# A change to a kernel

A Trainium2 kernel in raw Bass. Each change is traced through the code before it is run; then its result is given, and at the end why.

## The inputs

From the reference program:

~~~python
D_MODEL = 1024
BATCH = 1
SEQ = 1024
DEPTH = 1
N_META = 16
EPS = 1e-6
N_BRANCH = 4
POOL_WINDOWS = (2, 4, 8, 16)
POOL_GROUP = 64
POOL_W = POOL_GROUP * 4
MLA_HEADS = 8
QK_NOPE = 64
QK_ROPE = 32
V_DIM = 64
Q_RANK = 256
KV_RANK = 128
ROPE_THETA = 10000.0
MLA_W = MLA_HEADS * V_DIM
Q_BLOCK = 128
CONF_W = 256
CONF_K = 31
SC_W = 256
SC_K = 3
IN_SPLITS = (POOL_W, POOL_W,
             Q_RANK, KV_RANK, QK_ROPE, MLA_W,
             2 * CONF_W, CONF_W,
             3 * SC_W, SC_W,
             N_BRANCH * D_MODEL)
IN_W = sum(IN_SPLITS)
N_MEM = 256
D_MIX = D_MODEL
ML_HEADS = 4
ML_DH = D_MIX // 2 // ML_HEADS
ML_W = ML_HEADS * ML_DH
ML_CHUNK = 64
CONV_W = 4
FX_HEADS = 8
FX_DH = (D_MIX - ML_W) // FX_HEADS
FX_W = FX_HEADS * FX_DH
X_HEADS = 4
X_DH = D_MODEL // X_HEADS
D_FF = 4 * D_MODEL
IN_SIZES = (2 * ML_W, ML_W, ML_W, ML_HEADS, ML_HEADS, FX_W, FX_W, FX_W, FX_HEADS)
IN_COLS = 4 * ML_W + 2 * ML_HEADS + 3 * FX_W + FX_HEADS
def setup_inputs(seed=0):
    out = dict(first_inputs(seed))
    for name, value in second_inputs(seed + 1).items():
        if name != "x":
            out[name + "_2"] = value
    return out
def setup_inputs(seed=0):
    import zlib
    import numpy as np
    out = dict(_drawn_inputs(seed))
    spreads = {}
    factors = {'gate_bias': 8.0,
     'q_norm_g': 8.0,
     'kv_norm_g': 8.0,
     'conf_dw_b': 4.3,
     'conf_ln_g': 2.965,
     'conf_ln_b': 7.571,
     'ml_conv_b_2': 8.0,
     'ml_b_i_2': 64.0,
     'ml_b_f_2': 42.072,
     'fx_b_f_2': 34.928,
     'ln_x_2': 6.886,
     'ln_mem_2': 4.911}
    for name, (base, spread) in spreads.items():
        noise = np.random.default_rng([zlib.crc32(name.encode()), seed]).standard_normal(out[name].shape)
        drawn = base * np.exp(spread * noise) if base else spread * noise
        out[name] = __import__('jax').numpy.asarray(drawn.astype(out[name].dtype))
    for name, factor in factors.items():
        out[name] = (out[name] * factor).astype(out[name].dtype)
    return out
~~~

## The kernel

This version passes the check below. Parts that the changes do not touch are left out, as marked.

~~~python
from contextlib import ExitStack, contextmanager
import numpy as np
import concourse.bass as bass
from concourse import mybir
F32 = mybir.dt.float32
F32R = mybir.dt.float32r
ALU = mybir.AluOpType
ACT = mybir.ActivationFunctionType
AX = mybir.AxisListType
ds = bass.ds
P = 128
D = 1024
KT = D // P
S = 1024
ST = S // P
META = 16
L = META + S
HB = 512
# ... lines 19 to 44 left out
FIRST = {}
_n = 0
for _name, _it, _w in SEGMENTS:
    FIRST[_name] = _n
# ... lines 49 to 66 left out
        self.order, self.first = order, first
# ... lines 68 to 74 left out
        self.bank = banks
# ... lines 76 to 88 left out
TILES = (4, 5, 6, 7, 0, 1, 2, 3)
HALVES = {"w_o": 0, "ml_v": 2, "fx_v": 3, "w_out": 4, "w_xo": 6, "ffn": 8}
class Chain:
    def __init__(self, eng, sem):
        self.eng, self.sem, self.n, self.base = eng, sem, 0, 0
# ... lines 94 to 99 left out
        n0 = self.n
# ... lines 101 to 104 left out
def block_kernel(nc, x_d, meta_d, units_d, vecs_d, grows_d, consts_d, rope_d, poolw_d, mem_d, out_d):
# ... lines 106 to 109 left out
    x_t = x_d.rearrange("(t p) d -> p t d", p=P)
# ... lines 111 to 113 left out
    with ctx:
        def sb(name, shape, dt=F32):
            return ctx.enter_context(nc.sbuf_tensor(name, shape, dt))
        def sem(name):
            return ctx.enter_context(nc.semaphore(name))
        A_hi = sb("A_hi", [P, KT, L], F32R)
        A_lo = sb("A_lo", [P, KT, L], F32R)
# ... lines 121 to 124 left out
        ident, neg_future, neg_past, ones = (consts[:, j, :] for j in range(4))
        vecs = sb("vecs", [P, VCOLS])
        pool_w = sb("pool_w", [P, 2, P])
        stat = sb("stat", [P, 96])
# ... lines 129 to 144 left out
        def vec(name, j=0, rows=slice(0, P)):
            c = VEC[name] + j
            return vecs[rows, c:c + 1]
        X = xr("X", 0, [P, ST, D])
# ... lines 149 to 152 left out
        pre_t = norm_temps("pre", 0)
# ... lines 154 to 160 left out
        rope = ar("rope", 57472, [P, L])
# ... lines 162 to 165 left out
        mla_tmp = ar("mla_tmp", 79040, [P, S])
        mla_v = xr("mla_v", 0, [P, 9, P])
        mla_k = xr("mla_k", 4608, [P, 2, L])
        mla_p = xr("mla_p", 12928, [P, 2, L])
        mla_q = xr("mla_q", 21248, [P, 2, S])
        cq_raw = ar("cq_raw", 61632, [P, 2, S])
        ckv_raw = ar("ckv_raw", 70848, [P, L])
        cq_sq = ar("cq_sq", 0, [P, 2, S])
        ckv_sq = ar("ckv_sq", 8192, [P, L])
        diag = ar("diag", 12352, [P, ST, P])
        diag_meta = ar("diag_meta", 16448, [P, META])
# ... lines 177 to 203 left out
        ln1_t = norm_temps("ln1", 41216)
        ml_v = ar("ml_v", 0, [P, ST, 4, P + 1])
        rows = {nm: ar(f"row_{nm}", 16512 + 4096 * j, [P, S]) for j, nm in
# ... lines 207 to 234 left out
        ln2_t = norm_temps("ln2", 0)
        U_hi = ar("U_hi", 0, [P, KT, S], F32R)
        U_lo = ar("U_lo", 32768, [P, KT, S], F32R)
        relu = ar("relu", 65536, [P, 2, S])
        relu2 = ar("relu2", 73728, [P, S])
        lnf_t = norm_temps("lnf", 0)
        ps = ctx.enter_context(nc.psum_tensor("ps", [P, 8, HB], F32))
        def pair(k):
            return ps[:, 2 * k:2 * k + 2, :]
        w_landed = [sem("w_landed0"), sem("w_landed1")]
# ... lines 245 to 251 stand in the diff
        NORM = {"pre": (0, 0), "ln1": (9, 16), "lnmem": (17, 32), "lnx": (19, 48), "ln2": (27, 64)}
        STD = {"pre": 0, "ln1": 9, "lnmem": 17, "lnx": 19, "ln2": 20}
        NORM_END = {"pre": 9, "ln1": 17, "lnmem": 19, "lnx": 27, "ln2": 35}
        st_sq, st_col, st_std, st_diag, st_bc, cq_f, cq_h, cq_l = (sem(f"cq_{k}") for k in
            ("sq", "col", "std", "diag", "bc", "f", "h", "l"))
        kr_ready = sem("kr_ready")
        def asems(tag, more):
            return {k: sem(f"{tag}_{k}") for k in ("projA", "aux", "qk", "negmax", "p", "t", "pt", "pv", "o", "oT", "res",
                                                   "out") + more}
        s_mla, s_fx = asems("mla", ("proj", "projV", "hi")), asems("fx", ())
        cz, cln_f, cln_m, cln_sq, cln_col, cln_std, cln_diag, cln_bc, cln_n, cln_s, cln_f2, cln_hi, cln_lo = (
            sem(f"conf_{k}") for k in ("z", "conv", "mean", "sq", "col", "std", "diag", "bc", "norm", "silu", "prod", "hi", "lo"))
        g_sig, g_mul = sem("gate_sig"), sem("gate_mul")
        GATED = {"mla": 0, "conf": KT, "sc": 2 * KT, "pool": 3 * KT}
        sc_f, sc_h, sc_l = sem("sc_f"), sem("sc_h"), sem("sc_l")
        pl_p, pl_mm, pl_f, pl_h, pl_l = (sem(f"pool_{k}") for k in ("p", "mm", "f", "h", "l"))
        sp_hi, sp_lo = sem("split_hi"), sem("split_lo")
        SPLIT = {"m": 0, "mix": KT, "xo": 2 * KT}
        x_moved = sem("x_moved")
        y_sq, y_cp, y_std, post_g_in, x_new = sem("y_sq"), sem("y_cp"), sem("y_std"), sem("post_g_in"), sem("x_new")
        y_new = sem("y_new")
        sw = {k: sem(f"sweep_{k}") for k in ("ml_v", "fx_v", "w_out", "w_xo", "ffn")}
        bank_done = sem("bank_done")
        r_f, r_ln, r_u, r_m, r_tr, r_tc, r_em, rows_out = (sem(f"rows_{k}") for k in
            ("f", "ln", "u", "m", "tr", "tc", "em", "out"))
        ml = {k: sem(f"ml_{k}") for k in ("negm", "z", "conv", "qk", "sc", "mask", "decay", "pT", "num", "h1", "sq", "ss", "std",
                                          "h2", "hT", "out", "osig")}
        mem_in = sem("mem_in")
        xa = {k: sem(f"xa_{k}") for k in ("k", "v", "q", "sc", "nm", "p", "pn", "t", "pt", "vh", "o", "out")}
        ff = {k: sem(f"ff_{k}") for k in ("relu", "sq", "hi", "lo")}
        lf_std, lf_out, lf_st, lf_g = sem("lnf_std"), sem("lnf_out"), [sem("lnf_store0"), sem("lnf_store1")], sem("lnf_g")
        block = ctx.enter_context(nc.Block())
        @block.sync
        def _(sp):
            def load(n, slot, width, landed_from=None, n_static=None):
                sp.dma_start(w_raw[:, slot, 0:width], units_d[ds(n, 1), :, 0:width].rearrange("a p c -> (a p) c")
                             if not isinstance(n, int) else units_d[n, :, 0:width]).then_inc(w_landed[slot], 16)
            for name, iterations, widths in SEGMENTS:
                n0 = FIRST[name]
                if iterations == 1:
                    for u, width in enumerate(widths):
                        if n0 + u >= 2:
                            sp.wait_ge(w_lo_ready, n0 + u - 1)
                        load(n0 + u, (n0 + u) % 2, width)
                else:
                    with sp.Fori(0, iterations) as i:
                        for u, width in enumerate(widths):
                            sp.wait_ge(w_lo_ready, i * len(widths) + (n0 + u - 1))
# ... lines 300 to 306 left out
        def _(pool):
            def low(n, slot):
                pool.wait_ge(w_hi_ready, n + 1)
                nc.gpsimd.tensor_tensor(w_lo[:, slot, :], w_raw[:, slot, :], w_hi[:, slot, :].bitcast(F32),
                                        ALU.subtract).then_inc(w_lo_ready, 1)
# ... lines 312 to 319 left out
                    low(b - 1, 0)
            split = FIRST["ml_if"] + 2
            lows(0, split)
            for o, t in enumerate(TILES):
                pool.wait_ge(y_new, o + 1)
                nc.gpsimd.tensor_tensor(X[:, t, :], X[:, t, :], Y[:, t, :], ALU.add).then_inc(x_new, 1)
# ... lines 326 to 339 stand in the diff
            def unit(n, slot, k, meta_bank=None):
                pe.wait_ge(w_lo_ready, n + 1)
                outs = halves(k)
                if meta_bank is not None:
                    outs = outs + [(ps[:, meta_bank, 0:META], slice(0, META))]
                passes(outs, slot, 0, range(KT), P, A_hi, A_lo).then_inc(unit_done, 1)
            def transposes(src, out_of, count):
                last = None
                for j in range(count):
                    last = nc.tensor.transpose(out_of(j), src(j), ident)
                return last
            def norm(name, xn, tiles, pairs=(0, 1), free=None, between=None):
                s, (c0, _) = s_norm, NORM[name]
                for o in range(tiles):
                    if free is not None and o < 2:
                        free(o)
                    pe.wait_ge(s["xn"], c0 + o + 1)
                    if o >= 2:
                        pe.wait_ge(s["lo"], c0 + o - 1)
                    transposes(lambda j: xn[:, o % 2, j * P:(j + 1) * P],
# ... lines 360 to 367 stand in the diff
                    pe.wait_ge(s_norm["lo"], c0 + 4)
                    for u in range(units):
                        if o == 4:
# ... lines 371 to 383 stand in the diff
                for o, t in enumerate(tiles):
                    if kp == 0 and free is not None:
                        free(o)
                    tok = slice(off + t * P, off + (t + 1) * P)
                    for j in range(2):
                        k = 2 * kp + j
                        for q, (v, w) in enumerate(((hi, w_hi), (hi, w_lo), (lo, w_hi))):
                            last = nc.tensor.matmul(ps[:, bank + t, :], v[:, k, tok], w[:, slot, j * HB:(j + 1) * HB],
                                                    start=(k == 0 and q == 0), stop=(k == KT - 1 and q == 2))
# ... lines 393 to 437 stand in the diff
                    hh, qb, n, _, _ = steps.of(st)
                    head_ready(st)
                    prev = steps.before(st)
                    if prev is not None:
                        pe.wait_ge(s["p"], i * 16 + (prev + 1))
                    c = 0
                    while c < n:
                        w = min(HB, n - c)
                        last = nc.tensor.matmul(ps[:, steps.bank[st % ST] + c // HB, 0:w], q[0:rows, hh, qb * P:(qb + 1) * P],
                                                k[0:rows, hh, c:c + w], start=True, stop=True)
# ... lines 448 to 489 left out
            def turn_output(i, s, bank, o_sb):
                pe.wait_ge(s["o"], i * 2 + 2)
                for b in range(ST):
                    last = nc.tensor.transpose(ps[:, bank + b // 4, (b % 4) * P:(b % 4 + 1) * P], o_sb[:, b, :], ident)
                last.then_inc(s["oT"], 1)
            n0 = FIRST["mla_heads"]
            with pe.Fori(0, 4) as i:
                n = i * 2 + n0
                s = s_mla
                slot = n0 % 2
                pe.wait_ge(w_lo_ready, n + 1)
# ... lines 501 to 506 stand in the diff
                    out = ps[0:META, 7, 0:P] if b == 0 else ps[:, 5 + (b - 1) // 4, ((b - 1) % 4) * P:((b - 1) % 4 + 1) * P]
                    for q, (v, w) in enumerate(((ckv_hi, w_hi), (ckv_hi, w_lo), (ckv_lo, w_hi))):
                        last = nc.tensor.matmul(out, v[:, cols], w[:, slot, 640:768], start=(q == 0), stop=(q == 2))
                last.then_inc(s["proj"], 1)
                pe.wait_ge(s["res"], i + 1)
                passes([(ps[:, 0, :], slice(0, HB)), (ps[:, 1, :], slice(HB, S))],
                       slot, 256, range(2), P, cq_hi, cq_lo).then_inc(s["proj"], 1)
                pe.wait_ge(s["projV"], i * 2 + 1)
                pe.wait_ge(s["projA"], i * 6 + 3)
                passes([(ps[0:64, 3, :], slice(META, META + HB)), (ps[0:64, 4, :], slice(META + HB, L)),
                        (ps[0:64, 2, 0:META], slice(0, META))], slot, 512, [None], 64, ckv_hi, ckv_lo).then_inc(s["proj"], 1)
                passes([(ps[0:64, 5, :], slice(META, META + HB)), (ps[0:64, 6, :], slice(META + HB, L)),
# ... lines 519 to 524 stand in the diff
                          mla_p, mla_pT, 96, head_ready, lambda: pe.wait_ge(s["projA"], i * 6 + 6))
                pe.wait_ge(w_lo_ready, n + 2)
                passes([(ps[:, 5, :], slice(META, META + HB)), (ps[:, 6, :], slice(META + HB, L))],
                       (n0 + 1) % 2, 0, range(KT), P, A_hi, A_lo).then_inc(unit_done, 1)
                turn_output(i, s, 0, mla_o)
            pe.wait_ge(s_mla["res"], 5)
            n0 = FIRST["conf_in"]
            for u in range(6):
                if u in (2, 3):
                    pe.wait_ge(in_evac, 3 + u - 1)
# ... lines 535 to 537 left out
            pe.wait_ge(in_evac, 3 + 4)
            def gates(b, kts, hi, lo):
                n0 = FIRST[f"gates_{b}"]
                with pe.Fori(0, KT // 4) as i:
                    for h in range(2):
# ... lines 543 to 547 left out
                        pe.wait_ge(w_lo_ready, i * 6 + (n0 + u + 1))
# ... lines 549 to 551 left out
                        last.then_inc(unit_done, 1)
                pe.wait_ge(g_sig, GATED[b] + KT + 2)
                pe.wait_ge(g_mul, GATED[b] + KT + 2)
# ... lines 555 to 557 left out
            for u in range(8):
                if u in (2, 3, 6, 7):
                    pe.wait_ge(in_evac, 7 + {2: 1, 3: 2, 6: 2, 7: 2}[u])
# ... lines 561 to 579 left out
                if u == 5:
                    pe.wait_ge(cln_diag, 1)
                    for hb in range(2):
                        last = nc.tensor.matmul(ps[:, 6 + hb, :], ones, c_diag[:, 4 * hb:4 * hb + 4, :], start=True, stop=True)
                    last.then_inc(cln_bc, 1)
            n0 = FIRST["pool_in"]
            for u in range(4):
                pe.wait_ge(in_evac, 9 + (u + 1))
                unit(n0 + u, (n0 + u) % 2, u % 2, 4 + u % 2 if u < 2 else None)
            pe.wait_ge(in_evac, 9 + 6)
            pe.wait_ge(cln_lo, 2)
# ... lines 591 to 596 stand in the diff
                    last = nc.tensor.matmul(ps[:, 4 + 2 * t + hb, :], pool_w[:, t, :], pool_p[:, t, hb * HB:(hb + 1) * HB],
                                            start=True, stop=True)
                last.then_inc(pl_mm, 1)
            pe.wait_ge(pl_l, 2)
            gates("pool", 2, pool_hi, pool_lo)
            def sweep(name, split, hi, lo, off, evac):
                n0 = FIRST[name]
                for kp in range(4):
                    pe.wait_ge(sp_lo, SPLIT[split] + 2 * kp + 2)
                    sweep_unit(n0 + kp, (n0 + kp) % 2, kp, hi, lo, off)
                for kp in range(4):
                    sweep_unit(n0 + 4 + kp, (n0 + kp) % 2, kp, hi, lo, off,
# ... lines 609 to 615 stand in the diff
                if o == 4:
                    pe.wait_ge(r_f, 3)
            for kp in range(4):
                sweep_unit(n0 + kp, (n0 + kp) % 2, kp, A_hi, A_lo, META, free=rows_read)
            n0 = FIRST["ml_o"]
            for u in range(4):
                pe.wait_ge(sw["ml_v"], 2 * u + 2)
                unit(n0 + u, (n0 + u) % 2, (2, 3, 0, 1)[u])
# ... lines 624 to 639 left out
            def ml_head(i, next_k, next_q):
                pe.wait_ge(ml["qk"], i * 2 + 2)
                pe.wait_ge(ml["out"], i + 1)
                step = 0
                for tb in range(2):
                    for sb_ in range(4 * tb + 4):
                        c0 = max(sb_ * P, tb * HB)
                        w = (tb + 1) * HB - c0
                        if step >= 2:
                            pe.wait_ge(ml["pT"], i * 12 + (step - 1))
# ... lines 650 to 652 left out
                    pe.wait_ge(ml["pT"], i * 12 + step)
# ... lines 654 to 678 left out
            norm("lnmem", mem_t_[1], 2, (2, 3), lambda o: pe.wait_ge(sw["fx_v"], 2 * o + 6))
# ... lines 680 to 698 left out
            c0 = NORM["lnx"][0]
            def turned(i, o, e, read):
                pe.wait_ge(sw["w_out"], read)
                pe.wait_ge(s_norm["xn"], i * 2 + (c0 + o + 1))
                pe.wait_ge(s_norm["lo"], i * 2 + (c0 + o - 1))
                transposes(lambda j: lnx_t[1][:, e, j * P:(j + 1) * P],
                           lambda j: ps[:, (6, 0)[e] + j // 4, (j % 4) * P:(j % 4 + 1) * P], KT).then_inc(s_norm["tr"], 1)
            pe.wait_ge(sw["w_out"], ST + 2)
            n0 = FIRST["x_k"]
            with pe.Fori(0, 2) as i:
                for u in range(4):
                    pe.wait_ge(w_lo_ready, i * 4 + (n0 + u + 1))
                    pe.wait_ge(xa["k"], i * 4 + (u + 1))
                    passes([(ps[:, 4 + u % 2, 0:256], slice(0, 256))], (n0 + u) % 2, 0, range(KT), P, mem_hi, mem_lo)\
                        .then_inc(unit_done, 1)
# ... lines 714 to 716 left out
            pe.wait_ge(sw["w_out"], 2 * ST)
# ... lines 718 to 725 left out
            pe.wait_ge(s_norm["lo"], NORM_END["lnx"])
            n0 = FIRST["x_heads"]
            with pe.Fori(0, 4) as i:
# ... lines 729 to 744 left out
                for qb in range(ST):
# ... lines 746 to 750 left out
                    for mt in range(2):
                        last = nc.tensor.transpose(ps[:, 4 + qb % 2, mt * P:(mt + 1) * P], x_p[:, qb % 4, mt * P:(mt + 1) * P], ident)
# ... lines 753 to 755 left out
                for dt in range(2):
                    for hb in range(2):
                        for mt in range(2):
                            last = nc.tensor.matmul(ps[:, (6, 0)[dt] + hb, :], x_vh[:, mt, dt * P:(dt + 1) * P],
                                                    x_pT[:, mt, hb * HB:(hb + 1) * HB], start=(mt == 0), stop=(mt == 1))
                    last.then_inc(xa["o"], 1)
# ... lines 762 to 768 stand in the diff
                for u in range(u0, 8):
                    if u0 == 0 and u < 4:
                        pe.wait_ge(sw["ffn"], i * 16 + (2 * u + 2))
                    if u >= 4:
                        pe.wait_ge(ff["relu"], i * 8 + (u - 3))
                    unit(n + u, (n0 + u) % 2, ffn_pair(u))
                for kp in range(4):
                    pe.wait_ge(ff["lo"], i * 8 + (2 * kp + 3))
                    sweep_unit(n + (8 + kp), (n0 + kp) % 2, kp, U_hi, U_lo, 0,
                               free=lambda o: pe.wait_ge(ff["relu"], i * 8 + 8))
                for kp in range(4):
                    sweep_unit(n + (12 + kp), (n0 + kp) % 2, kp, U_hi, U_lo, 0,
                               free=lambda o: pe.wait_ge(sw["ffn"], i * 16 + (8 + o + 1)))
# ... lines 782 to 785 left out
        def _(act):
            chain = Chain(act, act_chain)
            fn = nc.scalar.activation
            def feed(n, slot, half):
                act.wait_ge(w_landed[slot], (half + 1) * 16)
                fn(w_hi[:, slot, :], w_raw[:, slot, :], ACT.Copy).then_inc(w_hi_ready, 1)
            def settle():
                act.sem_inc(settled, 1)
            def after(n_first, i, per, u):
                n = n_first + u
                if isinstance(i, int):
                    n += i * per
                    if n + 2 < UNITS:
                        act.wait_ge(unit_done, n + 1)
                        feed(n + 2, n % 2, (n + 2) // 2)
                else:
                    act.wait_ge(unit_done, i * per + (n + 1))
                    feed(i * per + (n + 2), n % 2, i * (per // 2) + (n + 2) // 2)
            def bank_ready(half, o, unit):
                if o + 1 < ST:
                    act.wait_ge(bank_done, 7 * half + o + 1)
                else:
                    act.wait_ge(unit_done, unit + 1)
            def done(n_first, i, per, u):
                act.wait_ge(unit_done, i * per + (n_first + u + 1))
            def norm(s, src, xn_t, dst_hi, order, col, off, pairs=(0, 1), ready=None, then=None):
                g, xn, sq = xn_t
                j = GROWS.index(s)
                c0, _ = NORM[s]
                act.dma_start(g[:, :], grows_d[j:j + 1, :].to_broadcast([P, D])).then_inc(s_norm["g"], 16)
                def stats(o):
                    if ready is not None:
                        ready(o)
                    chain(fn(sq[:, :], src(order[o]), ACT.Square, accum_out=stat[:, col + o:col + o + 1]))
                    fn(stat[:, col + 8 + o:col + 9 + o], stat[:, col + o:col + o + 1], ACT.Sqrt, scale=1.0 / D,
                       bias=vec("eps")).then_inc(s_norm["std"], 1)
                ahead = len(order) if then is not None else 1
                for o in range(ahead):
                    stats(o)
                if then is not None:
                    then()
                for o, t in enumerate(order):
                    if o + 1 < len(order) and o + 1 >= ahead:
                        stats(o + 1)
                    act.wait_ge(s_norm["tr"], c0 + o + 1)
                    fn(dst_hi[:, :, off + t * P:off + (t + 1) * P], pair(pairs[o % 2]).rearrange("p a (b c) -> p (a b) c", c=P),
# ... lines 832 to 852 stand in the diff
                if t == 0:
                    fn(A_hi[:, :, 0:META], ps[:, 4, 0:KT * META].rearrange("p (a b) -> p a b", b=META), ACT.Copy)\
                        .then_inc(s_norm["hi"], 1)
                else:
                    fn(A_hi[:, :, META + (t - 1) * P:META + t * P], pair((t - 1) % 2).rearrange("p a (b c) -> p (a b) c", c=P),
                       ACT.Copy).then_inc(s_norm["hi"], 1)
            n0 = FIRST["mla_in"]
# ... lines 860 to 883 stand in the diff
                first, per, cum = steps.first, steps.per, steps.cum
                def probs(st):
                    n = steps.of(st)[2]
                    act.wait_ge(s["negmax"], i * 16 + (st + 1))
                    if st >= 2:
                        act.wait_ge(s["t"], i * per + cum[st - 1])
                    fn(p[:, st % 2, 0:n], steps.scores(ps, st), ACT.Exp, bias=stat[:, 64 + st:65 + st], scale=scale,
# ... lines 891 to 911 left out
            act.wait_ge(cq_l, 2)
            act.sem_inc(s_mla["aux"], 1)
            with act.Fori(0, 4) as i, chain.loop(i, 4, 16 + 2):
# ... lines 915 to 925 left out
                fn(mla_k[0:64, 0, META:L], ps[0:64, 3:5, :], ACT.Copy).then_inc(s["projA"], 1)
                act.wait_ge(unit_done, n + 1)
                chain(fn(mla_k[0:64, 1, 0:META], ps[0:64, 7, 0:META], ACT.Copy))
                fn(mla_k[0:64, 1, META:L], ps[0:64, 5:7, :], ACT.Copy).then_inc(s["projA"], 1)
                after(n0, i, 2, 0)
                attention(i, s, MLA_STEPS, mla_p, mla_pT, 96 ** -0.5)
                act.wait_ge(unit_done, n + 2)
# ... lines 933 to 936 left out
                fn(mla_hi[:, ds(i, 1), :].rearrange("p a c -> p (a c)"), mla_tmp[:, :], ACT.Copy).then_inc(s["hi"], 1)
            n0 = FIRST["conf_in"]
            for u in range(6):
                done(n0, 0, 6, u)
                if u < 2:
                    chain(fn(c_gate[:, u, 0:META], ps[:, 4 + u, 0:META], ACT.Sigmoid))
                    fn(c_gate[:, u, META:L], pair(u), ACT.Sigmoid).then_inc(in_evac, 1)
                if u == 4:
                    act.wait_ge(cz, 2)
                if u >= 4:
                    fn(sil_cg[:, u - 4, :], pair(u % 2), ACT.Silu).then_inc(in_evac, 1)
# ... lines 948 to 1057 left out
            fn(em_col[:, :, :], ps[:, 6:8, :].rearrange("p a (b c) -> p (a b) c", c=P)[:, :, ML_F_ROW:ML_F_ROW + 4], ACT.Exp,
               scale=-1.0).then_inc(r_em, 1)
# ... lines 1060 to 1085 left out
            def ml_head(i, next_k, next_q):
                act.dma_start(negm_bc[:, :], negm_d[ds(i, 1), :].to_broadcast([P, S])).then_inc(ml["negm"], 16)
                act.wait_ge(ml["negm"], i * 16 + 16)
                step = 0
                for tb in range(2):
                    for sb_ in range(4 * tb + 4):
                        c0 = max(sb_ * P, tb * HB)
# ... lines 1093 to 1096 left out
                        bias = u_col[:, sb_, ds(i, 1)]
# ... lines 1098 to 1161 left out
            c0 = NORM["lnx"][0]
# ... lines 1163 to 1236 left out
            act.dma_start(lnf_t[0][:, :], grows_d[6:7, :].to_broadcast([P, D])).then_inc(lf_g, 16)
            for o, t in enumerate(TILES):
                act.wait_ge(sw["ffn"], 8 + 56 + o + 1)
                chain(fn(lnf_t[2][:, :], X[:, t, :], ACT.Square, accum_out=stat[:, t:t + 1]))
                fn(stat[:, 8 + t:9 + t], stat[:, t:t + 1], ACT.Sqrt, scale=1.0 / D, bias=vec("eps")).then_inc(lf_std, 1)
        @block.vector
        def _(dve):
            chain = Chain(dve, dve_chain)
            v = nc.vector
            class Norm:
# ... lines 1247 to 1251 left out
                def xn(self):
# ... lines 1253 to 1258 left out
                    if o >= 2:
                        dve.wait_ge(s_norm["tr"], self.c0 + o - 1)
                    v.scalar_tensor_tensor(self.t[1][:, o % 2, :], self.src(self.order[o]), stat[:, c:c + 1], self.t[0][:, :],
                                           ALU.mult, ALU.mult).then_inc(s_norm["xn"], 1)
                def low(self, o):
                    dve.wait_ge(s_norm["hi"], self.c0 + o + 1)
                    cols = slice(self.off + self.order[o] * P, self.off + (self.order[o] + 1) * P)
                    v.tensor_tensor(self.lo[:, :, cols], pair(self.pairs[o % 2]).rearrange("p a (b c) -> p (a b) c", c=P),
                                    self.hi[:, :, cols].bitcast(F32), ALU.subtract).then_inc(s_norm["lo"], 1)
# ... lines 1268 to 1276 left out
            for t in range(-1, ST):
# ... lines 1278 to 1283 left out
                if nt < ST:
                    dve.wait_ge(s_norm["std"], nt + 2)
                    chain(v.reciprocal(stat[:, 8 + nt:9 + nt], stat[:, 8 + nt:9 + nt]))
                    if nt >= 1:
                        dve.wait_ge(s_norm["tr"], nt)
                    v.scalar_tensor_tensor(xn[:, (nt + 1) % 2, :], X[:, nt, :], stat[:, 8 + nt:9 + nt], g[:, :],
                                           ALU.mult, ALU.mult).then_inc(s_norm["xn"], 1)
                dve.wait_ge(s_norm["hi"], t + 2)
                if t < 0:
                    v.tensor_tensor(A_lo[:, :, 0:META], ps[:, 4, 0:KT * META].rearrange("p (a b) -> p a b", b=META),
                                    A_hi[:, :, 0:META].bitcast(F32), ALU.subtract).then_inc(s_norm["lo"], 1)
                else:
                    cols = slice(META + t * P, META + (t + 1) * P)
# ... lines 1297 to 1333 stand in the diff
                    n = steps.of(st)[2]
                    dve.wait_ge(s["qk"], i * 16 + (st + 1))
                    chain(v.tensor_tensor(scores[:, n - P:n], scores[:, n - P:n], neg_future, ALU.add))
                    chain(v.tensor_reduce(stat[:, 64 + st:65 + st], scores, AX.X, ALU.max))
                    v.tensor_scalar(stat[:, 64 + st:65 + st], stat[:, 64 + st:65 + st], -scale, None, ALU.mult)\
                        .then_inc(s["negmax"], 1)
# ... lines 1340 to 1354 left out
            dve.sem_inc(s_mla["res"], 1)
            dve.sem_inc(s_mla["out"], 1)
            with dve.Fori(0, 4) as i, chain.loop(i, 4, 4 + 32 + 2):
                s = s_mla
                for hh, (cnt, b0) in enumerate(((1, 3), (3, 0))):
# ... lines 1360 to 1362 left out
                    rotary(mla_q[r64, hh, :], lambda r: ps[r, b0:b0 + 2, :], mla_rot, slice(META, L)).then_inc(s["projV"], 1)
# ... lines 1364 to 1367 left out
                v.tensor_tensor(mla_tmp[:, :], pair(0).rearrange("p a b -> p (a b)"), sil_mg[:, :], ALU.mult).then_inc(s["res"], 1)
                dve.wait_ge(s["hi"], i + 1)
# ... lines 1370 to 1374 left out
            for t in range(2):
                dve.wait_ge(unit_done, n0 + 3 + t)
# ... lines 1377 to 1390 left out
            def gates(b, first, kind):
                n0 = FIRST[f"gates_{b}"]
                if first:
                    dve.sem_inc(g_mul, 2)
# ... lines 1395 to 1503 left out
            ln1 = Norm("ln1", lambda t: X[:, t, :], ln1_t, A_hi, A_lo, TILES, 32, META, (2, 3))
# ... lines 1505 to 1563 left out
            def ml_head(i, next_k):
# ... lines 1565 to 1569 left out
                step = 0
                for tb in range(2):
                    for sb_ in range(4 * tb + 4):
                        c0 = max(sb_ * P, tb * HB)
# ... lines 1574 to 1628 left out
            def residual(key, i, hb, last_unit, then=None):
                half = HALVES[key] + hb
# ... lines 1631 to 1645 left out
            c0 = NORM["lnx"][0]
            def lnx_tile(i, o, e):
# ... lines 1648 to 1652 left out
                cols = ds(i * (2 * P) + (META + o * P), P)
# ... lines 1654 to 1676 left out
            ln2 = Norm("ln2", lambda t: X[:, t, :], ln2_t, A_hi, A_lo, TILES, 0, META)
# ... lines 1678 to 1683 left out
            dve.sem_inc(ff["lo"], 1)
# ... lines 1685 to 1690 left out
                    v.tensor_tensor(U_lo[:, u, :], relu2[:, :], U_hi[:, u, :].bitcast(F32), ALU.subtract).then_inc(ff["lo"], 1)
# ... lines 1692 to 1710 left out
def _units(i):
# ... lines 1712 to 1727 left out
        for place, cols in groups:
# ... lines 1729 to 1732 left out
    def halves(w):
        for hb in range(2):
            for kp in range(4):
                put(slabs(w, kp, hb * HB))
    off = {}
# ... lines 1738 to 1740 left out
        off[nm] = c
# ... lines 1742 to 1809 left out
def _vectors(i):
# ... lines 1811 to 1813 left out
    def cols(w):
# ... lines 1815 to 1852 left out
def kernel(**inputs):
# ... lines 1854 to 1856 left out
    pool_w = np.zeros((P, 2, P), np.float32)
# ... lines 1858 to 1878 left out
~~~

## The check

Each version is built for the chip and then run in the instruction-level simulator with its race detector on. The run must end, and the outputs must be finite and agree with the reference within bounds. A version can fail by a data race, a semaphore race, a deadlock, NaN or inf, wrong values, a read of memory that it has not written, or a refusal by the build. The simulator fills memory that was never written with NaN and refuses most reads of bytes that still belong to an earlier tile.

## Change 1, to the kernel above

~~~diff
--- before.py
+++ after.py
@@ -245,7 +245,7 @@
         w_hi_ready, w_lo_ready, unit_done = sem("w_hi_ready"), sem("w_lo_ready"), sem("unit_done")
         settled = sem("settled")
         act_chain, dve_chain = sem("act_chain"), sem("dve_chain")
-        consts_in, x_in, meta_in = sem("consts_in"), sem("x_in"), sem("meta_in")
+        consts_in, meta_in, late_in, x_in = sem("consts_in"), sem("meta_in"), sem("late_in"), [sem(f"x_in{c}") for c in range(4)]
         in_evac = sem("in_evac")
         in_evac_v = sem("in_evac_v")
         s_norm = {k: sem(f"norm_{k}") for k in ("g", "std", "xn", "tr", "hi", "lo")}
@@ -326,14 +326,15 @@
             lows(split, UNITS)
         @block.tensor
         def _(pe):
-            def passes(outs, slot, off, kts, m, hi, lo, step=P):
+            def passes(outs, slot, off, kts, m, hi, lo, step=P, first=True, final=True):
                 last = None
                 for j, k in enumerate(kts):
                     o = off + j * step
                     for q, (w, v) in enumerate(((w_hi, hi), (w_hi, lo), (w_lo, hi))):
                         for out, cols in outs:
                             last = nc.tensor.matmul(out, w[:, slot, o:o + m], v[:, k, cols] if k is not None else v[:, cols],
-                                                    start=(j == 0 and q == 0), stop=(j == len(kts) - 1 and q == 2))
+                                                    start=(first and j == 0 and q == 0),
+                                                    stop=(final and j == len(kts) - 1 and q == 2))
                 return last
             def halves(k, rows=slice(0, P), off=META):
                 return [(ps[rows, 2 * k, :], slice(off, off + HB)), (ps[rows, 2 * k + 1, :], slice(off + HB, off + S))]
@@ -360,8 +361,8 @@
                                lambda j: ps[:, 2 * pairs[o % 2] + j // 4, (j % 4) * P:(j % 4 + 1) * P], KT).then_inc(s["tr"], 1)
                     if between is not None:
                         between(o)
-            def lead_in(name, n0, units, pairs=(0, 1)):
-                c0 = NORM[name][0]
+            def lead_in(c0, n0, units, pairs=(0, 1), half=1):
+                cols = slice(META + half * HB, META + (half + 1) * HB)
                 def work(o):
                     if o < 4:
                         return
@@ -371,13 +372,13 @@
                             pe.wait_ge(w_lo_ready, n0 + u + 1)
                         for k in range(2 * (o - 4), 2 * (o - 4) + 2):
                             for q, (w, v) in enumerate(((w_hi, A_hi), (w_hi, A_lo), (w_lo, A_hi))):
-                                nc.tensor.matmul(ps[:, 2 * pairs[u] + 1, :], w[:, (n0 + u) % 2, k * P:(k + 1) * P], v[:, k, META + HB:L],
+                                nc.tensor.matmul(ps[:, 2 * pairs[u] + half, :], w[:, (n0 + u) % 2, k * P:(k + 1) * P], v[:, k, cols],
                                                  start=(k == 0 and q == 0), stop=(k == KT - 1 and q == 2))
                 return work
-            def lead_out(name, n0, units, pairs=(0, 1)):
+            def lead_out(name, n0, units, pairs=(0, 1), half=0):
                 pe.wait_ge(s_norm["lo"], NORM_END[name])
                 for u in range(units):
-                    passes(halves(pairs[u])[0:1], (n0 + u) % 2, 0, range(KT), P, A_hi, A_lo).then_inc(unit_done, 1)
+                    passes(halves(pairs[u])[half:half + 1], (n0 + u) % 2, 0, range(KT), P, A_hi, A_lo).then_inc(unit_done, 1)
             def sweep_unit(n, slot, kp, hi, lo, off, tiles=TILES, free=None, signal=True, bank=0):
                 pe.wait_ge(w_lo_ready, n + 1)
                 last = None
@@ -393,45 +394,50 @@
                     if kp == 3 and signal and o + 1 < len(tiles):
                         last.then_inc(bank_done, 1)
                 last.then_inc(unit_done, 1)
-            pe.wait_ge(consts_in, 48)
+            pe.wait_ge(consts_in, 32)
             pe.wait_ge(s_norm["xn"], 1)
             for j in range(KT):
                 last = nc.tensor.transpose(ps[:, 4, j * META:(j + 1) * META], pre_t[1][0:META, 0, j * P:(j + 1) * P],
                                            ident[0:META, 0:META])
             last.then_inc(s_norm["tr"], 1)
+            n0 = FIRST["mla_in"]
+            lead = lead_in(1, n0, 2, (2, 3), half=0)
             for t in range(ST):
                 pe.wait_ge(s_norm["xn"], t + 2)
                 if t >= 2:
                     pe.wait_ge(s_norm["lo"], t)
                 transposes(lambda j: pre_t[1][:, (t + 1) % 2, j * P:(j + 1) * P],
                            lambda j: ps[:, 2 * (t % 2) + j // 4, (j % 4) * P:(j % 4 + 1) * P], KT).then_inc(s_norm["tr"], 1)
-            pe.wait_ge(s_norm["lo"], ST + 1)
-            n0 = FIRST["mla_in"]
-            for u in range(4):
-                if u >= 2:
-                    pe.wait_ge(in_evac, u - 1)
-                unit(n0 + u, (n0 + u) % 2, u % 2, None if u < 2 else 4 + u % 2)
+                lead(t)
+            lead_out("pre", n0, 2, (2, 3), half=1)
+            pe.wait_ge(in_evac, 1)
+            unit(n0 + 2, n0 % 2, 0, 4)
             pe.wait_ge(st_sq, 1)
             for b in range(ST):
                 for t in range(2):
-                    nc.tensor.matmul(ps[:, 6, b:b + 1], cq_sq[:, t, b * P:(b + 1) * P], ones[:, 0:1],
-                                     start=(t == 0), stop=(t == 1))
+                    last = nc.tensor.matmul(ps[:, 5, 32 + b:33 + b], cq_sq[:, t, b * P:(b + 1) * P], ones[:, 0:1],
+                                            start=(t == 0), stop=(t == 1))
+            last.then_inc(st_col, 1)
+            pe.wait_ge(w_lo_ready, n0 + 4)
+            outs = halves(3) + [(ps[:, 5, 0:META], slice(0, META))]
+            slot = (n0 + 3) % 2
+            passes(outs, slot, 0, range(0, 4), P, A_hi, A_lo, final=False)
+            pe.wait_ge(st_diag, 1)
+            for hb in range(2):
+                last = nc.tensor.matmul(ps[:, 2 + hb, :], ones, diag[:, 4 * hb:4 * hb + 4, :], start=True, stop=True)
+            last.then_inc(st_bc, 1)
+            passes(outs, slot, 4 * P, range(4, KT), P, A_hi, A_lo, first=False).then_inc(unit_done, 1)
             pe.wait_ge(st_sq, 2)
             for b in range(ST):
-                nc.tensor.matmul(ps[:, 6, 8 + b:9 + b], ckv_sq[:, META + b * P:META + (b + 1) * P], ones[:, 0:1],
+                nc.tensor.matmul(ps[:, 5, 40 + b:41 + b], ckv_sq[:, META + b * P:META + (b + 1) * P], ones[:, 0:1],
                                  start=True, stop=True)
-            nc.tensor.matmul(ps[0:META, 6, 16:17], ckv_sq[:, 0:META], ones[:, 0:1], start=True, stop=True).then_inc(st_col, 1)
+            nc.tensor.matmul(ps[0:META, 5, 48:49], ckv_sq[:, 0:META], ones[:, 0:1], start=True, stop=True).then_inc(st_col, 1)
             pe.wait_ge(in_evac, 3)
-            pe.wait_ge(kr_ready, 1)
-            pe.wait_ge(st_diag, 1)
-            for hb in range(2):
-                last = nc.tensor.matmul(ps[:, hb, :], ones, diag[:, 4 * hb:4 * hb + 4, :], start=True, stop=True)
-            last.then_inc(st_bc, 1)
             pe.wait_ge(st_diag, 2)
             for hb in range(2):
-                nc.tensor.matmul(ps[:, 2 + hb, :], ones, diag[:, 4 * hb:4 * hb + 4, :], start=True, stop=True)
-            nc.tensor.matmul(ps[:, 7, 0:META], ones[0:META, :], diag_meta[0:META, :], start=True, stop=True).then_inc(st_bc, 1)
-            pe.wait_ge(cq_l, 2)
+                nc.tensor.matmul(ps[:, hb, :], ones, diag[:, 4 * hb:4 * hb + 4, :], start=True, stop=True)
+            nc.tensor.matmul(ps[:, 5, 64:64 + META], ones[0:META, :], diag_meta[0:META, :], start=True, stop=True).then_inc(st_bc, 1)
+            pe.wait_ge(cq_l, 1)
             def attention(i, s, steps, q, k, v_of, p, pT, rows, head_ready, turn_ready):
                 first, per, cum = steps.first, steps.per, steps.cum
                 def scores(st):
@@ -501,6 +507,8 @@
                 passes([(o, slice(c.start - META, c.stop - META)) for o, c in
                         ((ps[:, 3, :], slice(META, META + HB)), (ps[:, 4, :], slice(META + HB, L)))],
                        slot, 0, range(2), P, cq_hi, cq_lo).then_inc(s["proj"], 1)
+                pe.wait_ge(cq_l, 2)
+                pe.wait_ge(kr_ready, 1)
                 pe.wait_ge(s["aux"], i + 1)
                 for b in range(9):
                     cols = slice(0, META) if b == 0 else slice(META + (b - 1) * P, META + b * P)
@@ -519,6 +527,7 @@
                         (ps[0:64, 7, 0:META], slice(0, META))], slot, 576, [None], 64, ckv_hi, ckv_lo).then_inc(unit_done, 1)
                 def head_ready(st):
                     if st == 0:
+                        pe.wait_ge(kr_ready, 2)
                         pe.wait_ge(s["projV"], i * 2 + 2)
                         pe.wait_ge(s["projA"], i * 6 + 5)
                 attention(i, s, MLA_STEPS, mla_q, mla_k, lambda b, hh, r: mla_v[0:r, b, hh * 64:(hh + 1) * 64],
@@ -591,6 +600,7 @@
             gates("conf", 2, conf_hi, conf_lo)
             pe.wait_ge(sc_l, 2)
             gates("sc", 2, sc_hi, sc_lo)
+            pe.wait_ge(late_in, 32)
             for t in range(2):
                 pe.wait_ge(pl_p, t + 1)
                 for hb in range(2):
@@ -609,7 +619,7 @@
                                free=lambda o: pe.wait_ge(evac, o + 1))
             sweep("w_o", "m", A_hi, A_lo, META, y_cp)
             n0 = FIRST["ml_if"]
-            norm("ln1", ln1_t[1], ST, (2, 3), lambda o: pe.wait_ge(y_cp, ST + 2 * o + 2), lead_in("ln1", n0, 1))
+            norm("ln1", ln1_t[1], ST, (2, 3), lambda o: pe.wait_ge(y_cp, ST + 2 * o + 2), lead_in(NORM["ln1"][0], n0, 1))
             lead_out("ln1", n0, 1)
             n0 = FIRST["ml_v"]
             def rows_read(o):
@@ -762,7 +772,7 @@
             pe.wait_ge(xa["out"], 10)
             sweep("w_xo", "xo", A_hi, A_lo, META, sw["w_xo"])
             n0 = FIRST["ffn"]
-            norm("ln2", ln2_t[1], ST, (0, 1), lambda o: pe.wait_ge(sw["w_xo"], ST + 2 * o + 6), lead_in("ln2", n0, 2, (2, 3)))
+            norm("ln2", ln2_t[1], ST, (0, 1), lambda o: pe.wait_ge(sw["w_xo"], ST + 2 * o + 6), lead_in(NORM["ln2"][0], n0, 2, (2, 3)))
             lead_out("ln2", n0, 2, (2, 3))
             def ffn_group(i, u0):
                 n = i * 16 + n0
@@ -832,21 +842,22 @@
                        ACT.Copy).then_inc(s_norm["hi"], 1)
             act.dma_start(meta_x[0:META, :], meta_d).then_inc(meta_in, 16)
             act.dma_start(vecs[:, :], vecs_d).then_inc(consts_in, 16)
+            act.dma_start(pre_t[0][:, :], grows_d[0:1, :].to_broadcast([P, D])).then_inc(s_norm["g"], 16)
             act.dma_start(consts[:, :, :], consts_d).then_inc(consts_in, 16)
-            act.dma_start(pool_w[:, :, :], poolw_d).then_inc(consts_in, 16)
-            act.dma_start(pre_t[0][:, :], grows_d[0:1, :].to_broadcast([P, D])).then_inc(s_norm["g"], 16)
-            act.dma_start(X[:, :, :], x_t).then_inc(x_in, 16)
-            act.dma_start(rope[:, :], rope_d).then_inc(meta_in, 16)
+            for c in range(4):
+                act.dma_start(X[:, 2 * c:2 * c + 2, :], x_t[:, 2 * c:2 * c + 2, :]).then_inc(x_in[c], 16)
+            act.dma_start(pool_w[:, :, :], poolw_d).then_inc(late_in, 16)
+            act.dma_start(rope[:, :], rope_d).then_inc(late_in, 16)
             feed(0, 0, 0)
             feed(1, 1, 0)
-            act.wait_ge(meta_in, 32)
-            act.wait_ge(consts_in, 48)
+            act.wait_ge(meta_in, 16)
+            act.wait_ge(consts_in, 32)
             chain(fn(pre_t[2][0:META, :], meta_x[0:META, :], ACT.Square, accum_out=stat[0:META, 16:17]))
             fn(stat[0:META, 17:18], stat[0:META, 16:17], ACT.Sqrt, scale=1.0 / D, bias=vec("eps", rows=slice(0, META)))\
                 .then_inc(s_norm["std"], 1)
-            act.wait_ge(x_in, 16)
             for t in range(ST + 1):
                 if t < ST:
+                    act.wait_ge(x_in[t // 2], 16)
                     chain(fn(pre_t[2][:, :], X[:, t, :], ACT.Square, accum_out=stat[:, t:t + 1]))
                     fn(stat[:, 8 + t:9 + t], stat[:, t:t + 1], ACT.Sqrt, scale=1.0 / D, bias=vec("eps")).then_inc(s_norm["std"], 1)
                 act.wait_ge(s_norm["tr"], t + 1)
@@ -860,24 +871,24 @@
             act.wait_ge(s_norm["lo"], ST + 1)
             for u in range(2):
                 done(n0, 0, 4, u)
-                fn(cq_raw[:, u, :], pair(u), ACT.Identity).then_inc(in_evac, 1)
+                fn(cq_raw[:, u, :], pair(2 + u), ACT.Identity).then_inc(in_evac, 1)
                 after(n0, 0, 4, u)
             act.wait_ge(in_evac, 2)
             fn(cq_sq[:, :, :], cq_raw[:, :, :], ACT.Square).then_inc(st_sq, 1)
-            done(n0, 0, 4, 2)
+            act.wait_ge(st_col, 1)
+            fn(stat[:, 32:40], ps[:, 5, 32:40], ACT.Sqrt, scale=1.0 / 256, bias=vec("eps")).then_inc(st_std, 1)
             chain(fn(ckv_raw[:, 0:META], ps[:, 4, 0:META], ACT.Identity))
             fn(ckv_raw[:, META:L], pair(0), ACT.Identity).then_inc(in_evac, 1)
             after(n0, 0, 4, 2)
             act.wait_ge(in_evac, 3)
             fn(ckv_sq[:, :], ckv_raw[:, :], ACT.Square).then_inc(st_sq, 1)
-            after(n0, 0, 4, 3)
-            act.wait_ge(st_col, 1)
-            fn(stat[:, 32:40], ps[:, 6, 0:8], ACT.Sqrt, scale=1.0 / 256, bias=vec("eps")).then_inc(st_std, 1)
-            fn(stat[:, 40:48], ps[:, 6, 8:16], ACT.Sqrt, scale=1.0 / 128, bias=vec("eps")).then_inc(st_std, 1)
-            fn(stat[0:META, 48:49], ps[0:META, 6, 16:17], ACT.Sqrt, scale=1.0 / 128, bias=vec("eps", rows=slice(0, META)))\
-                .then_inc(st_std, 1)
             act.wait_ge(cq_f, 1)
             fn(cq_hi[:, :, :], cq_raw[:, :, :], ACT.Copy).then_inc(cq_h, 1)
+            act.wait_ge(st_col, 2)
+            fn(stat[:, 40:48], ps[:, 5, 40:48], ACT.Sqrt, scale=1.0 / 128, bias=vec("eps")).then_inc(st_std, 1)
+            fn(stat[0:META, 48:49], ps[0:META, 5, 48:49], ACT.Sqrt, scale=1.0 / 128, bias=vec("eps", rows=slice(0, META)))\
+                .then_inc(st_std, 1)
+            after(n0, 0, 4, 3)
             act.wait_ge(cq_f, 2)
             fn(ckv_hi[:, :], ckv_raw[:, :], ACT.Copy).then_inc(cq_h, 1)
             def attention(i, s, steps, p, pT, scale):
@@ -1297,37 +1308,41 @@
                     v.tensor_tensor(A_lo[:, :, cols], pair(t % 2).rearrange("p a (b c) -> p (a b) c", c=P),
                                     A_hi[:, :, cols].bitcast(F32), ALU.subtract).then_inc(s_norm["lo"], 1)
             n0 = FIRST["mla_in"]
-            dve.wait_ge(unit_done, n0 + 4)
             r64, r96 = slice(64, 96), slice(96, 128)
             def rotary(dst_of, src_of, tmp, rope_cols):
                 chain(v.tensor_tensor(tmp[r64, 0:rope_cols.stop - rope_cols.start], src_of(r96), rope[r96, rope_cols], ALU.mult))
                 chain(v.tensor_tensor(dst_of, src_of(r64), rope[r64, rope_cols], ALU.mult))
                 return v.tensor_tensor(dst_of, dst_of, tmp[r64, 0:rope_cols.stop - rope_cols.start], ALU.add)
-            chain(rotary(mla_k[r64, 0, 0:META], lambda r: ps[r, 5, 0:META], mla_tmp, slice(0, META)))
-            chain(rotary(mla_k[r64, 0, META:L], lambda r: ps[r, 2:4, :], mla_tmp, slice(META, L)))
-            v.tensor_copy(mla_k[r64, 1, :], mla_k[r64, 0, :]).then_inc(kr_ready, 1)
-            dve.wait_ge(st_std, 3)
-            chain(v.reciprocal(stat[:, 32:48], stat[:, 32:48]))
-            chain(v.reciprocal(stat[0:META, 48:49], stat[0:META, 48:49]))
             id_b = ident.rearrange("p (a c) -> p a c", a=1).to_broadcast([P, ST, P])
             def diagonal(dst, c):
                 return v.tensor_tensor(dst, id_b, stat[:, c:c + 8].rearrange("p (a b) -> p a b", b=1).to_broadcast([P, ST, P]),
                                        ALU.mult)
+            dve.wait_ge(st_std, 1)
+            chain(v.reciprocal(stat[:, 32:40], stat[:, 32:40]))
             diagonal(diag[:, :, :], 32).then_inc(st_diag, 1)
             dve.wait_ge(st_bc, 1)
-            chain(v.tensor_scalar(diag_meta[0:META, :], ident[0:META, 0:META], stat[0:META, 48:49], None, ALU.mult))
-            diagonal(diag[:, :, :], 40).then_inc(st_diag, 1)
-            bc = pair(0).rearrange("p a b -> p (a b)")
+            bc = pair(1).rearrange("p a b -> p (a b)")
             chain(v.scalar_tensor_tensor(cq_raw[:, 0, :], cq_raw[:, 0, :], vec("q_g", 0), bc, ALU.mult, ALU.mult))
             v.scalar_tensor_tensor(cq_raw[:, 1, :], cq_raw[:, 1, :], vec("q_g", 1), bc, ALU.mult, ALU.mult).then_inc(cq_f, 1)
             dve.wait_ge(cq_h, 1)
             v.tensor_tensor(cq_lo[:, :, :], cq_raw[:, :, :], cq_hi[:, :, :].bitcast(F32), ALU.subtract).then_inc(cq_l, 1)
+            dve.wait_ge(st_std, 3)
+            chain(v.reciprocal(stat[:, 40:48], stat[:, 40:48]))
+            chain(v.reciprocal(stat[0:META, 48:49], stat[0:META, 48:49]))
+            chain(v.tensor_scalar(diag_meta[0:META, :], ident[0:META, 0:META], stat[0:META, 48:49], None, ALU.mult))
+            diagonal(diag[:, :, :], 40).then_inc(st_diag, 1)
+            dve.wait_ge(unit_done, n0 + 4)
+            dve.wait_ge(late_in, 32)
+            chain(rotary(mla_k[r64, 0, 0:META], lambda r: ps[r, 5, 0:META], mla_tmp, slice(0, META)))
             dve.wait_ge(st_bc, 2)
-            chain(v.scalar_tensor_tensor(ckv_raw[:, 0:META], ckv_raw[:, 0:META], vec("kv_g"), ps[:, 7, 0:META], ALU.mult, ALU.mult))
-            v.scalar_tensor_tensor(ckv_raw[:, META:L], ckv_raw[:, META:L], vec("kv_g"), pair(1).rearrange("p a b -> p (a b)"),
+            chain(v.scalar_tensor_tensor(ckv_raw[:, 0:META], ckv_raw[:, 0:META], vec("kv_g"), ps[:, 5, 64:64 + META], ALU.mult, ALU.mult))
+            v.scalar_tensor_tensor(ckv_raw[:, META:L], ckv_raw[:, META:L], vec("kv_g"), pair(0).rearrange("p a b -> p (a b)"),
                                    ALU.mult, ALU.mult).then_inc(cq_f, 1)
             dve.wait_ge(cq_h, 2)
             v.tensor_tensor(ckv_lo[:, :], ckv_raw[:, :], ckv_hi[:, :].bitcast(F32), ALU.subtract).then_inc(cq_l, 1)
+            chain(rotary(mla_k[r64, 0, META:L], lambda r: ps[r, 6:8, :], mla_tmp, slice(META, L)))
+            dve.sem_inc(kr_ready, 1)
+            v.tensor_copy(mla_k[r64, 1, :], mla_k[r64, 0, :]).then_inc(kr_ready, 1)
             def attention(i, s, steps, scale, o_sb):
                 def maximum(st):
                     scores = steps.scores(ps, st)
~~~

### Trace

1. Hunks in order.
 - Semaphores: `late_in` is added and `x_in` becomes a list of four.
 - `passes` gains `first`/`final`.
 - `lead_in` takes `c0` and `half`; `lead_out` takes `half`.
 - PE prologue: `consts_in` 48→32. `lead_in(1, n0, 2, (2, 3), half=0)` puts units 0 and 1 in banks 4..7. Unit 2 uses banks 0, 1 and 4. Unit 3 uses banks 6, 7 and 5, split around a broadcast into banks 2, 3. Statistic columns go to bank 5, columns 32..48 and 64..80.
 - MLA loop: waits on `cq_l` 2, `kr_ready` 1 and `kr_ready` 2.
 - Pool: `late_in` 32. ln1 and ln2 callers pass `NORM[...]`.
 - ACT: DMA order, per-chunk `x_in`, statistics reordered. DVE: reordered, with rotary after the diagonals.

2. Loads. `consts_in` receives vecs and consts, 32 in all; every waiter waits for 32. `meta_in` receives 16, and ACT waits for 16. `late_in` receives pool_w and rope, 32. Each wait is for the full total, so no partial sum can satisfy one early. Chunk c has its own semaphore: t=0 waits `x_in[0]`, t=7 waits `x_in[3]`. DVE reads X[:, nt, :] after `s_norm["std"]` nt+2, whose increment follows ACT's wait on that chunk. Gain g is waited on in lines left out; its semaphore is unchanged.

3. Meta bank against the lead. The meta transpose writes bank 4, columns 0:128. Lead unit 0, half 0, writes bank 2*2+0=4, starting at t=4. Is meta evacuated by then? At t=4 PE has waited `s_norm["lo"]` ≥ 4, so meta's lo (the first increment) is complete. The wait in `work` is `lo` ≥ c0+4 = 5: meta plus tiles 0..3. Half 0 covers tokens META..META+512, exactly tiles 0..3 in this natural order. This closes.

4. Lead matmuls: t=4 takes k 0,1; t=7 takes k 6,7, stopping at k=7. Unit 0 is in bank 4, unit 1 in bank 6, interleaved but in different banks. `lead_out` half=1 waits `lo` ≥ `NORM_END["pre"]`=9, then writes banks 5 and 7. Units 0 and 1 signal `unit_done` there, after their half 0 in PE order. No meta columns for units 0, 1: those had None before as well.

5. Does the lead deadlock against feeding? At o=4 PE waits `w_lo_ready` n0+u+1 with n0=FIRST["mla_in"]=0, so 1 and 2. ACT runs feeds 0 and 1 before the norm loop, and Pool's `low` needs only `w_hi_ready`. This is free of a cycle.

6. ACT after the norm: done(0) copies pair(2), banks 4,5, into cq_raw[0], in_evac=1; after(0) feeds unit 2. done(1) copies pair(3), in_evac=2; feeds unit 3. PE for unit 2 waits `in_evac` 1 and `unit` waits `w_lo_ready` 3; it writes banks 0,1 and 4. Banks 0,1 held norm tiles 6 (pair 0), read by ACT hi and DVE lo; `lo`≥9 in lead_out closes those. Bank 4 is read by the first copy; in_evac 1 closes.

7. cq_sq at byte 0 of the arena overlaps pre_t at 0. ACT writes cq_sq after `in_evac` 2, and before that `s_norm["lo"]` ST+1. pre xn readers (PE transposes) finished before the final lo. cq_raw at 61632 lies above rope, which is 57472+4160=61632. rope is now loaded earlier or later than before only in queue order; pre_t's extent is left out, but rope was already loaded during pre before.

8. Column sums: PE waits `st_sq` 1, meaning cq_sq done, after in_evac 2. It writes bank 5, columns 32..39. Bank 5 was read by copy u=0, complete. Two-step groups per column b: start at t=0 clears bits for the whole bank, then t=1 accumulates on the same column, before the next start. Earlier columns keep their data. Then st_col=1.

9. ACT waits `st_col` 1, reads bank 5 32:40, and writes std. It dropped `done(n0, 0, 4, 2)`. Is unit 2 complete? Unit 2's matmuls precede the column matmuls on PE, and matmuls complete in program order per the Trainium skill's TensorE page; st_col sits on a later matmul. That orders the reads of bank 4 and pair(0).

10. PE meanwhile proceeds to unit 3, first half: banks 6, 7 and bank 5 columns 0:16. Bank 5 is being read by ACT's Sqrt at columns 32:40 while PE writes columns 0:16 of bank 5. What orders them? After `last.then_inc(st_col, 1)` PE waits `w_lo_ready` n0+4=4, i.e. unit 3's low. Unit 3 was fed by ACT's after(u=1), before the cq_sq Square, so that wait may pass long before the Sqrt. No `st_std` wait stands on PE until `st_diag` 1, which comes after `passes(outs, slot, 0, range(0, 4), ...)`. Hence the first pass writes bank 5, on all four quadrants (m=128), concurrently with ACT's read. The PSUM page says two engines in one bank and quadrant collide even at disjoint columns.

11. Does timing save it? Within each pass outputs go bank 6, bank 7, bank 5, so the first bank-5 write comes after two 512-column matmuls, roughly 0.4 µs. The ACT read waits on the semaphore then runs about 0.2 µs. The windows may touch or just miss, but a race check goes by ordering, if it treats the bank as the unit. Byte overlap itself: columns 0..16 versus 32..40 are disjoint.

12. Is there a second such pair? Second half of unit 3 writes bank 5 0:16 after `st_diag` 1, which needs `st_std` 1, hence the Sqrt is done. ckv sums write bank 5 columns 40..48 after `st_sq` 2. ACT's read of them waits `st_col` 2. PE then waits `st_diag` 2, which needs `st_std` 3, before writing 64:80: closed. DVE's rotary reads bank 5 columns 0:16 after `unit_done` 4 and `late_in`, while PE's 64:80 matmul may run: DVE increments `st_diag` 2, then goes straight to the rotary read of ps[r, 5, 0:META]. PE writes ps[:, 5, 64:80] on the same `st_diag` 2, after two 512-column matmuls. `dve.wait_ge(st_bc, 2)` stands only after that rotary. So a second unordered pair exists, on the same bank and partitions 64..127: PE write against DVE read.

13. Does the accumulation survive the split? Unit 3's bank 5 group starts at k=0 q=0 and clears bank 5's bits; cq column data has no pending accumulation. The broadcast goes to banks 2, 3, last used by norm tile 7 and evacuated at lo 9. ckv starts clear bits after unit 3 stopped. Values hold.

14. Remaining order. `diag` is overwritten at `st_diag` 2 after DVE's `st_bc` 1. pair(0) broadcast for ckv waits `in_evac` 3, which covers the ckv_raw copies. stat columns: reciprocals of 32:40 and 40:48 each follow their std increments; `st_std` counts 1, 2, 3 in ACT order. after(n0,0,4,2) feeds unit 4 and needs `unit_done` 3: `unit` 2 signals. No cycle: ACT's `cq_f` 1 needs `st_bc` 1, which needs `st_diag` 1 on DVE.

15. MLA start: PE waits `cq_l` 1, and projection writes banks 3 and 4 while DVE's rotary still reads ps[6:8]. Bank 3 was read as bc in pair(1) for cq_f, before `cq_l` 1. `kr_ready` 1 comes by `dve.sem_inc` after the chained rotary, which waits for its own completion; it guards banks 5 and up before the v projection. `kr_ready` 2 guards mla_k row 1. These are ordered.

16. Weighing: values, counts and waits trace clean; the remaining faults are bank-5 sharing without an order, PE write versus ACT Sqrt read (step 10) and PE write versus DVE rotary read (step 12). Both leave a PSUM bank conflict open on one bank and quadrant, at disjoint columns. The first is met earlier. Whether the check sees it depends on its treating the bank as the unit or on the windows meeting. The forecast is a data race on bank 5, held with moderate confidence.

Verdict before the run: it fails with a data race (chance of passing: 42 in 100).

### Result

The version failed with a data race.

~~~text
PsumBankConflict: PSUM bank conflict (core 0): Activation READ(ps) and the earlier PE WRITE(ps) both use PSUM bank 5, partitions 0-31, and nothing orders them: the earlier instruction is PE instruction #274 and engine Activation is only synchronized with PE instructions through #256.
Prior Instruction I-1301 :  PE Matmult out=[dt.float32@ps_set+2560:[[4096, 128], [1, 16]]] in=[dt.float32r@A_hi_set+1040:[[8320, 128], [1, 16]], dt.float32r@w_lo_set+1152:[[2048, 128], [1, 128]]] start_tensor_calc=False stop_tensor_calc=False tile_size=(128, 128) tile_position=(0, 0) 
Current Instruction I-9776 : ACT Activation wait:S[cq_col]>=1 out=[dt.float32@stat_set+32:[[96, 128], [1, 8]]] in=[dt.float32@ps_set+2592:[[4096, 128], [1, 8]], dt.float32@vecs_set+159:[[160, 128], [1, 1]], 0.00390625, 0] func=ActivationFunctionType.Sqrt  update:S[cq_std]++1
~~~

## Trying a fix

Step 10 found it: PE #274 writes bank 5, columns 0:16 (2560 = 5*512), while the Sqrt reads column 32 (2592), synchronized only through #256, the column sums. PE must wait for `st_std` 1. Step 12's pair needs curing too: bank 2 frees the meta broadcast from the rotary read.

~~~diff
--- before.py
+++ after.py
@@ -420,4 +420,5 @@
             last.then_inc(st_col, 1)
             pe.wait_ge(w_lo_ready, n0 + 4)
+            pe.wait_ge(st_std, 1)
             outs = halves(3) + [(ps[:, 5, 0:META], slice(0, META))]
             slot = (n0 + 3) % 2
@@ -437,5 +438,5 @@
             for hb in range(2):
                 nc.tensor.matmul(ps[:, hb, :], ones, diag[:, 4 * hb:4 * hb + 4, :], start=True, stop=True)
-            nc.tensor.matmul(ps[:, 5, 64:64 + META], ones[0:META, :], diag_meta[0:META, :], start=True, stop=True).then_inc(st_bc, 1)
+            nc.tensor.matmul(ps[:, 2, 64:64 + META], ones[0:META, :], diag_meta[0:META, :], start=True, stop=True).then_inc(st_bc, 1)
             pe.wait_ge(cq_l, 1)
             def attention(i, s, steps, q, k, v_of, p, pT, rows, head_ready, turn_ready):
@@ -1336,5 +1337,5 @@
             chain(rotary(mla_k[r64, 0, 0:META], lambda r: ps[r, 5, 0:META], mla_tmp, slice(0, META)))
             dve.wait_ge(st_bc, 2)
-            chain(v.scalar_tensor_tensor(ckv_raw[:, 0:META], ckv_raw[:, 0:META], vec("kv_g"), ps[:, 5, 64:64 + META], ALU.mult, ALU.mult))
+            chain(v.scalar_tensor_tensor(ckv_raw[:, 0:META], ckv_raw[:, 0:META], vec("kv_g"), ps[:, 2, 64:64 + META], ALU.mult, ALU.mult))
             v.scalar_tensor_tensor(ckv_raw[:, META:L], ckv_raw[:, META:L], vec("kv_g"), pair(0).rearrange("p a b -> p (a b)"),
                                    ALU.mult, ALU.mult).then_inc(cq_f, 1)
~~~

`st_std` 1 completes the Sqrt read before unit 3 touches bank 5, and ACT needs only `st_col` 1 for it, so no cycle arises. Bank 2 was read as `bc` before `st_diag` 2, and its next PE write follows `cq_l` 2; the first MLA projection uses banks 3 and 4. The second `st_std` increment follows PE's new wait through `st_bc` and `cq_f`. A fault in the moved rotary or in left-out aliases remains the risk. Chance of passing: 84 in 100.

The patched version passed the check.

The run confirms that the added wait and the move to bank 2 together satisfy the check. Neither was run alone, so no run shows that the move is needed; that rests on the code as step 12 reads it. The patched version was not run on a chip. The patch cures the fault. It gives up the overlap of the first Sqrt with unit 3's first half, including its writes to banks 6 and 7. Another mend, not run, would put the sums for `cq_sq` in bank 4, outside columns 0:16, which hold unit 2's meta columns until ACT copies them after the Sqrt.

## Why change 1 failed

The rule that decides the case is in the check's message and in the Trainium skill's PSUM page alike: two engines on one bank and quadrant must be ordered, even at disjoint columns.

In the kernel before the change the sums sat in bank 6, and PE waited for `st_diag` 1 before its next writes. The meta broadcast went to bank 7, behind `kr_ready` 1.

A chip would be harmed where the accesses meet: `PSUM_COLLISION`, with wrong data likely in the read.

The trace in hindsight. Step 10 decided it: it named the bank, both accesses, the wait that does not help and `st_diag` as the first one that would. Step 11 weighed only the first write to bank 5, but the first half of unit 3 makes twelve, and #274 is the sixth, so missing the first would not keep the accesses apart. Its other doubt is settled: the checker treats the bank and quadrant as the unit, since columns 0..16 and 32..40 do not overlap. Step 12's second pair, the DVE rotary read against the PE write of columns 64:80, was not run on its own. The patched version does not have it, because the meta broadcast now goes to bank 2. Step 7 rested partly on left-out lines about `pre_t`.

To carry over. When a change packs small statistics into a PSUM bank that a matmul pass also writes, check for each read by another engine which wait holds back the next TensorE write to that bank and quadrant, whatever the columns.
